# A change to a kernel

A Trainium2 kernel in raw Bass. Each change is traced through the code before it is run; then its result is given, and at the end why.

## The inputs

From the reference program:

~~~python
D_MODEL = 1024
BATCH = 1
SEQ = 512
DEPTH = 1
CHUNK = 64
EPS = 1e-6
NEG_INF = -1e30
CONV_CH = 512
CONV_K = 31
N_Q_HEADS = 8
N_KV_HEADS = 2
HEAD_DIM = 64
Q_GROUP = N_Q_HEADS // N_KV_HEADS
ATTN_WIDTH = N_Q_HEADS * HEAD_DIM
KV_WIDTH = N_KV_HEADS * HEAD_DIM
WINDOW = 128
WINDOW_CHUNKS = WINDOW // CHUNK
BAND = WINDOW_CHUNKS * CHUNK
N_BRANCH = 2
OFF_CONV = 0
OFF_Q = OFF_CONV + 2 * CONV_CH
OFF_K = OFF_Q + ATTN_WIDTH
OFF_V = OFF_K + KV_WIDTH
OFF_GATE = OFF_V + KV_WIDTH
IN_COLS = OFF_GATE + N_BRANCH * D_MODEL
PEER_HEADS = 8
PEER_NKEYS = 128
PEER_N = PEER_NKEYS * PEER_NKEYS
PEER_QDIM = 256
PEER_HALF = PEER_QDIM // 2
PEER_TOPK = 16
PEER_BLOCK = 128
N_MOD = 6
kernel_name = "hybrid_conv_swa_peer_block"
_drawn_inputs = setup_inputs
def setup_inputs(seed: int = 0) -> dict:
    key = jax.random.key(seed)
    ks = jax.random.split(key, 24)
    f32 = jnp.float32
    nrm = lambda k, shape, sc: jax.random.normal(k, shape, f32) * sc
    return {
        "x": nrm(ks[0], (BATCH, SEQ, D_MODEL), 1.0),
        "c": nrm(ks[1], (BATCH, D_MODEL), 1.0),
        "w_ada": nrm(ks[2], (DEPTH, D_MODEL, N_MOD * D_MODEL), D_MODEL ** -0.5),
        "b_ada": nrm(ks[3], (DEPTH, N_MOD * D_MODEL), 0.02),
        "g_norm1": 1.0 + nrm(ks[4], (DEPTH, D_MODEL), 0.02),
        "w_in": nrm(ks[5], (DEPTH, D_MODEL, IN_COLS), D_MODEL ** -0.5),
        "w_dw": nrm(ks[6], (DEPTH, CONV_K, CONV_CH), CONV_K ** -0.5),
        "b_dw": nrm(ks[7], (DEPTH, CONV_CH), 0.02),
        "ln_g": 1.0 + nrm(ks[8], (DEPTH, CONV_CH), 0.02),
        "ln_b": nrm(ks[9], (DEPTH, CONV_CH), 0.02),
        "w_conv_out": nrm(ks[10], (DEPTH, CONV_CH, D_MODEL), CONV_CH ** -0.5),
        "w_attn_out": nrm(ks[11], (DEPTH, ATTN_WIDTH, D_MODEL), ATTN_WIDTH ** -0.5),
        "attn_sinks": nrm(ks[12], (DEPTH, N_Q_HEADS), 0.5),
        "w_out": nrm(ks[13], (DEPTH, D_MODEL, D_MODEL), D_MODEL ** -0.5),
        "g_norm2": 1.0 + nrm(ks[14], (DEPTH, D_MODEL), 0.02),
        "w_pq": nrm(ks[15], (DEPTH, D_MODEL, PEER_HEADS * PEER_QDIM), D_MODEL ** -0.5),
        "sub_keys": nrm(ks[16], (DEPTH, PEER_HEADS, 2, PEER_NKEYS, PEER_HALF), PEER_HALF ** -0.5),
        "peer_u": nrm(ks[17], (DEPTH, PEER_N, D_MODEL), D_MODEL ** -0.5),
        "peer_v": nrm(ks[18], (DEPTH, PEER_N, D_MODEL), PEER_TOPK ** -0.5),
        "g_final": 1.0 + nrm(ks[19], (D_MODEL,), 0.02),
    }
def setup_inputs(seed=0):
    import zlib
    import numpy as np
    out = dict(_drawn_inputs(seed))
    spreads = {}
    factors = {'b_ada': 2.745,
     'g_norm1': 5.462,
     'b_dw': 6.081,
     'ln_g': 27.589,
     'ln_b': 27.118,
     'attn_sinks': 8.0,
     'g_norm2': 16.569,
     'g_final': 7.839}
    for name, (base, spread) in spreads.items():
        noise = np.random.default_rng([zlib.crc32(name.encode()), seed]).standard_normal(out[name].shape)
        drawn = base * np.exp(spread * noise) if base else spread * noise
        out[name] = jnp.asarray(drawn.astype(out[name].dtype))
    for name, factor in factors.items():
        out[name] = (out[name] * factor).astype(out[name].dtype)
    return out
~~~

## The kernel

This version passes the check below. Parts that the changes do not touch are left out, as marked.

~~~python
import math
import numpy as np
import concourse.bass as bass
from concourse import mybir
from contextlib import ExitStack
P = 128
D = 1024
T = 512
KT = D // P
TB = T // P
CT = 4
TAPS = 31
TAPS_BEFORE = 11
HEADS = 8
HD = 64
PAIRS = HEADS // 2
KEYS = 256
PH = 8
NK = 128
TOPK = 16
SLOTS = PH * TOPK
ROWBUF = 8
EPS = 1e-6
DB = TB - 1
DT = DB * P
XT = NK
HT = 32
PIECES = DT // HT
PRING = 3
EARLY = XT // 8
BODY = 16
LATE = BODY - BODY // 8
TURNS = XT // BODY
R_CONV, R_GATE, R_PROJ, R_WOUT, R_PQ, ROUNDS = 0, 1, 3, 4, 5, 7
MODS = 6
CAND = 65
N_RMS1 = 0
N_CONV = 1
N_QKV = N_CONV + 2 * CT
N_LN = N_QKV + 6
N_PROJ = N_LN + 2
N_WOUT = N_PROJ + 2 * KT - 4
N_RMS2 = N_WOUT + KT
N_PQ = N_RMS2 + 1
N_LIST = N_PQ + 2 * PH
BANKS = 4
def build(nc, stream, wada, wqkv, skT, xT, cols, rows, biasd, identd, puT, pu, pv, gmat, hsave, out):
    f32, f32r, i32, u32 = mybir.dt.float32, mybir.dt.float32r, mybir.dt.int32, mybir.dt.uint32
    ALU, ACT, AX = mybir.AluOpType, mybir.ActivationFunctionType, mybir.AxisListType
    NEG = -3.0e38
    with ExitStack() as ctx:
        def sb(name, shape, dt=f32):
            return ctx.enter_context(nc.sbuf_tensor(name, shape, dt))
        def sem(name):
            return ctx.enter_context(nc.semaphore(name))
# ... lines 56 to 63 left out
        bias = low[:, 2 * D:4 * D].rearrange("p (h k) -> p h k", k=KEYS)
# ... lines 65 to 68 left out
        ones = sb("ones", [P, P])
# ... lines 70 to 95 left out
        iotan = sb("iotan", [P, NK])
# ... lines 97 to 101 left out
        gates = front.enter_context(nc.sbuf_tensor("gates", [P, 2 * KT, T], f32))
        PADT = T + TAPS - 1
        WORK = CT * PADT + CT * T + 2 * T + PAIRS * T + T
        W = front.enter_context(nc.sbuf_tensor("work", [P, WORK], f32))
# ... lines 106 to 125 left out
        Q = mid[:, :]
        qh = Q[:, 0:4 * T].rearrange("p (e s t) -> p e s t", e=2, s=2)
        sc = Q[:, 4 * T:4 * T + 2 * 8 * NK].rearrange("p (e r n) -> p e r n", e=2, r=8)
        o1 = 4 * T + 2 * 8 * NK
        sc2 = Q[:, o1:o1 + 8 * NK].rearrange("p (r n) -> p r n", r=8)
        o1 += 8 * NK
        cand, cand2 = (Q[:, o1 + e * 512:o1 + e * 512 + TB * CAND].rearrange("p (b n) -> p b n", b=TB) for e in range(2))
        hot = low[:, 2 * D:4 * D].rearrange("p (s b k a) -> p s b k a", s=2, b=TB, k=TOPK)
# ... lines 134 to 145 left out
        g2row = stats[:, :]
        early = mid[:, 0:EARLY * DT].rearrange("p (n t) -> p n t", n=EARLY)
        piece = big[:, 4 * D:16 * D].rearrange("p (a i t) -> p a i t", a=PRING, i=NK)
        ohj = low[:, 0:2 * D].rearrange("p (s j) -> p s j", j=NK)
        ohi = low[:, 2 * D:4 * D].rearrange("p (s j) -> p s j", j=NK)
        lists = att[:, 0:3 * DT].rearrange("p (q t) -> p q t", q=3)
        uraw = big[:, 0:2 * D].rearrange("p (s f) -> p s f", s=2)
        vraw = big[:, 4 * D:8 * D].rearrange("p (s a f) -> p s a f", s=2, a=2)
        row = big[:, 8 * D:16 * D].rearrange("p (s f) -> p s f", f=D)
        acc = low[:, 0:2 * D].rearrange("p (a d) -> p a d", a=2)
        yout = row[:, 1:1 + TB, :]
        graw = att[:, 0:8 * DT].rearrange("p (s h a t) -> p s h a t", s=2, h=PIECES, a=4)
        gel = att[:, 8 * DT:10 * DT].rearrange("p (s t) -> p s t", s=2)
        ps = ctx.enter_context(nc.psum_tensor("ps", [P, 8, 512], f32))
        PT_B, O_B = ps[:, 6, :], ps[:, 7, :]
        MOD = ps[:, 7, 0:MODS * KT]
# ... lines 162 to 170 left out
        ada_used, macc_ready = sem("ada_used"), sem("macc_ready")
        consts = sem("consts")
        cond_ready = sem("cond_ready")
        tile_done = sem("tile_done")
        bank_free = [sem(f"bank_free{b}") for b in range(BANKS)]
        mod_done = sem("mod_done")
        mod_ready = sem("mod_ready")
        sq_ready, sq_used = sem("sq_ready"), sem("sq_used")
        scaled = sem("scaled")
        n_ready = sem("n_ready")
        gate_done, gate_taken = sem("gate_done"), sem("gate_taken")
        gates_ready = sem("gates_ready")
        s_done, s_biased = sem("s_done"), sem("s_biased")
        nmx_ready, exp_done, p_ready = sem("nmx_ready"), sem("exp_done"), sem("p_ready")
        pt_done, pt_ready = sem("pt_done"), sem("pt_ready")
        o_done, o_ready = sem("o_done"), sem("o_ready")
        dve_step = sem("dve_step")
        dve_turn = sem("dve_turn")
        y_ready, yc_ready, yn_ready, silu_ready = sem("y_ready"), sem("yc_ready"), sem("yn_ready"), sem("silu_ready")
        merged = sem("merged")
        attn_projected, attn_merged = sem("attn_projected"), sem("attn_merged")
        sc_done, sc_ready, sc_free = sem("sc_done"), sem("sc_ready"), sem("sc_free")
        pos_ready, sel_free = sem("pos_ready"), sem("sel_free")
        pool_step = sem("pool_step")
        sm_in, sm_exp = sem("sm_in"), sem("sm_exp")
        list_in = sem("list_in")
        xhi_ready, xlo_ready = sem("xhi_ready"), sem("xlo_ready")
        oh_ready, oh_used, g_taken = sem("oh_ready"), sem("oh_used"), sem("g_taken")
        piece_out = [sem(f"piece_out{k}") for k in range(PRING)]
        side_done, side_free = sem("side_done"), sem("side_free")
        h_saved, h_here = [sem(f"h_saved{e}") for e in range(2)], sem("h_here")
        u_here, v_here, g_here = ([sem(f"{w}_here{e}") for e in range(2)] for w in "uvg")
        ulo_early = sem("ulo_early")
        uhi_ready, ulo_ready, vhi_ready, vlo_ready = (sem(f"{w}_ready") for w in ("uhi", "ulo", "vhi", "vlo"))
        u_done, v_done = sem("u_done"), sem("v_done")
        gel_ready, a_ready, ahi_ready, alo_ready = (sem(f"{w}_ready") for w in ("gel", "a", "ahi", "alo"))
        idx_ready = sem("idx_ready")
        slot_copied, pool_turn = sem("slot_copied"), sem("pool_turn")
        row_here = [sem(f"row_here{b}") for b in range(ROWBUF)]
        row_used = sem("row_used")
        dots_ready, gelu_ready = sem("dots_ready"), sem("gelu_ready")
        y_sum, y_sq, y_std, y_out = sem("y_sum"), sem("y_sq"), sem("y_std"), sem("y_out")
        def freed(eng, n):
            eng.wait_ge(bank_free[n % BANKS], n // BANKS + 1)
        block = ctx.enter_context(nc.Block())
        @block.sync
        def _(sp):
            sp.dma_start(colv[:, :], cols).then_inc(small_here, 16)
            def load_round(r, wait):
                for s in range(4):
                    if wait:
                        sp.wait_ge(pair_begun, r * 4 + s - 2)
                    sp.dma_start(wring[:, s, :, :, :].rearrange("p a b c -> p (a b c)"),
                                 stream[bass.ds(r * 4 + s, 1), :, :].rearrange("a p f -> (a p) f")
                                 ).then_inc(w_here[s], 16)
            def load_ada(g, wait):
                for e in range(4):
                    if wait:
                        sp.wait_ge(ada_used, g * 4 + e - 3)
                    sp.dma_start(aring[:, e, :], wada[bass.ds(g * 4 + e, 1), :, :].rearrange("a p f -> (a p) f")
                                 ).then_inc(ada_here[e], 16)
            load_ada(0, False)
            sp.dma_start(hT, xT).then_inc(x_here, 16)
            with sp.Fori(1, 2 * KT // 4) as g:
                load_ada(g, True)
            load_round(0, False)
            sp.dma_start(mid[:, :], wqkv).then_inc(qkvw_here, 16)
            with sp.Fori(2 * KT // 4, MODS * KT // 4) as g:
                load_ada(g, True)
            sp.dma_start(ident[:, :], identd).then_inc(late_here, 16)
            sp.dma_start(rowv[:, :], rows).then_inc(late_here, 16)
            sp.wait_ge(ada_used, MODS * KT)
            sp.dma_start(bias, biasd).then_inc(late_here, 16)
            sp.dma_start(skw, skT).then_inc(late_here, 16)
            with sp.Fori(1, ROUNDS) as r:
                load_round(r, True)
            sp.wait_ge(tile_done, N_LIST)
            def load_u(n, e):
                sp.dma_start(uraw[:, e, :], puT[bass.ds(n, 1), :, :].rearrange("a p f -> (a p) f")
                             ).then_inc(u_here[e], 16)
            for n in range(2):
                load_u(n, n)
            def piece_to_dram(r, k):
                sp.wait_ge(g_taken, r * 24 + 8 * (k + 1) + 4)
                sp.dma_start(gmat[bass.ds(r * PRING + k, 1), :, :].rearrange("a p f -> (a p) f"),
                             piece[:, k, :, :].rearrange("p i t -> p (i t)")).then_inc(piece_out[k], 16)
            with sp.Fori(0, PIECES // PRING) as r:
                for i, k in enumerate((None, 0, 1, 2)):
                    sp.wait_ge(ulo_early, r * 4 + i + 1)
# ... lines 260 to 262 left out
            def load_v(g, e):
                sp.wait_ge(vlo_ready, g * BODY + 2 * e + 2)
                sp.dma_start(vraw[:, e % 2, :, :],
                             pv[bass.ds((g * BODY + 2 * e) * P, 2 * P), :].rearrange("(a p) f -> p a f", p=P)
                             ).then_inc(v_here[e % 2], 16)
            def load_g(g, q):
                sp.wait_ge(a_ready, g * BODY + 4 * q + 4)
                sp.dma_start(graw[:, q % 2, :, :, :].rearrange("p h a t -> p h (a t)"),
                             gmat[:, :, bass.ds((g * BODY + 4 * q) * HT, 4 * HT)].rearrange("h p f -> p h f")
                             ).then_inc(g_here[q % 2], 16)
            def load_turn(g, last=False):
                i = 0
                for e in range(BODY // 2):
                    if e % 2 == 0:
                        load_g(g, e // 2)
                    load_v(g, e)
                    for _ in range(1 if e % 4 == 3 else 2):
                        if not (last and i >= LATE - 2):
                            sp.wait_ge(ulo_ready, g * LATE + i + 1)
                            load_u(g * LATE + (EARLY + 2 + i), i % 2)
                        i += 1
            for k in range(PRING):
                sp.wait_ge(piece_out[k], 16 * (PIECES // PRING + 1))
            sp.wait_ge(ulo_early, EARLY + 1)
            with sp.Fori(0, TURNS - 1) as g:
                load_turn(g)
            for e in range(2):
# ... lines 290 to 296 left out
            sp.wait_ge(out_done, 16 * TB)
        @block.gpsimd
        def _(pool):
            nc.gpsimd.memset(ones[:, :], 1.0).then_inc(consts, 1)
            nc.gpsimd.memset(eps[:, :], EPS).then_inc(consts, 1)
            nc.gpsimd.memset(u[:, :, 0:TAPS - 1], 0.0).then_inc(consts, 1)
            nc.gpsimd.iota(iotan[:, :], pattern=[[1, NK]], base=0, channel_multiplier=0,
                           allow_small_or_imprecise_dtypes=True).then_inc(consts, 1)
            for k in range(KT):
                pool.wait_ge(xhi_ready, k + 1)
                nc.gpsimd.tensor_tensor(xs[:, 1, k, :], nT[:, k, P:T], xs[:, 0, k, :].bitcast(f32), ALU.subtract
                                        ).then_inc(xlo_ready, 1)
            nc.gpsimd.memset(zeros[:, :], 0.0).then_inc(consts, 1)
            nc.gpsimd.sem_inc(sel_free, 1)
            STEPS = 9
            with pool.Fori(0, PH // 2) as h2:
                for e in range(2):
                    n = [e * STEPS]
                    h = h2 * 2 + e
                    def pstep(ins):
                        n[0] += 1
                        ins.then_inc(pool_step, 1)
                        pool.wait_ge(pool_step, h2 * (2 * STEPS) + n[0])
                        nc.gpsimd.sem_inc(pool_turn, 1)
                    pool.wait_ge(pos_ready, h + 1)
                    for half, dst in enumerate((isel, jsel)):
                        x = hot[:, half]
                        pstep(nc.gpsimd.tensor_tensor(x, x, vidf[e][:, :, half, :].unsqueeze(2)
                                                      .broadcast_to([P, TB, TOPK, TOPK]), ALU.mult))
                        for w in (8, 4, 2):
                            pstep(nc.gpsimd.tensor_tensor(x[:, :, :, 0:w], x[:, :, :, 0:w], x[:, :, :, w:2 * w],
                                                          ALU.add))
                        i = nc.gpsimd.tensor_tensor(dst[:, :, bass.ds(h, 1), :].rearrange("p b a k -> p b (a k)"),
                                                    x[:, :, :, 0], x[:, :, :, 1], ALU.add)
                        if half == 0:
                            pstep(i)
                        else:
                            i.then_inc(sel_free, 1)
            def rest_early(n, e):
                pool.wait_ge(uhi_ready, n + 1)
                nc.gpsimd.sem_inc(pool_turn, 1)
                nc.gpsimd.tensor_tensor(Us[:, e, 1, :], uraw[:, e, :], Us[:, e, 0, :].bitcast(f32), ALU.subtract
                                        ).then_inc(ulo_early, 1)
            with pool.Fori(0, EARLY // 2) as n2:
                for e in range(2):
                    rest_early(n2 * 2 + e, e)
            rest_early(EARLY, 0)
            def fetch(table, k0, r0, wait):
                for s in range(ROWBUF):
                    if wait:
                        pool.wait_ge(row_used, k0 + (r0 - ROWBUF + s + 1))
                    nc.gpsimd.tensor_copy(islot[:, s:s + 1], eidx[:, bass.ds(k0 + s, 1)]).then_inc(slot_copied, 1)
                    pool.wait_ge(slot_copied, k0 + (r0 + s + 1))
                    nc.gpsimd.sem_inc(pool_turn, 1)
                    nc.gpsimd.indirect_dma_start(
                        out=row[:, s, :], out_offset=None, in_=table,
                        in_offset=bass.IndirectOffsetOnAxis(ap=islot[:, s:s + 1], axis=0)).then_inc(row_here[s], 16)
            pool.wait_ge(idx_ready, 1)
            for k in range(PRING):
                pool.wait_ge(piece_out[k], 16 * (PIECES // PRING + 1))
            fetch(pu, 0, 0, False)
            with pool.Fori(1, SLOTS // ROWBUF) as group:
                fetch(pu, group * ROWBUF, 0, True)
            with pool.Fori(0, SLOTS // ROWBUF) as group:
                fetch(pv, group * ROWBUF, SLOTS, True)
        @block.tensor
        def _(pe):
            def bank(n):
                if n >= BANKS:
                    pe.wait_ge(bank_free[n % BANKS], n // BANKS)
                return ps[:, n % BANKS, :]
            def column_sums(n, sq0, count):
                o = bank(n)
                for k in range(count):
                    pe.wait_ge(sq_ready, sq0 + k + 1)
                    mm = nc.tensor.matmul(o, ones[:, :], sq[:, (sq0 + k) % 2, :], start=(k == 0), stop=(k == count - 1))
                    mm.then_inc(sq_used if k < count - 1 else tile_done, 1)
            def modulation(q):
                pe.wait_ge(macc_ready, q + 1)
                for c in range(KT):
                    mm = nc.tensor.matmul((MOD if q < 2 else MOD2)[:, q * KT + c:q * KT + c + 1], macc[:, q, c * P:(c + 1) * P], ones[:, 0:1],
                                          start=True, stop=True)
                return mm
            def product(o, lhs, rhs, count=KT, begins=False, need=None):
                for k in range(count):
                    if need is not None:
                        pe.wait_ge(n_ready, need + k + 1)
                    mm = nc.tensor.matmul(o, lhs(k), rhs(k), start=(k == 0), stop=(k == count - 1))
                    if begins and k == 0:
                        mm.then_inc(pair_begun, 1)
                return mm
# ... lines 388 to 406 left out
            for j in range(2, 6):
                freed(pe, N_QKV + j)
            pe.wait_ge(late_here, 64)
            def att_scores(a):
# ... lines 411 to 423 left out
            def gate_tile(a):
                s, j = a % 8 // 2, a % 2
                if j == 0:
                    pe.wait_ge(w_here[s], (a // 8 + R_GATE + 1) * 16)
                if a >= 2:
                    pe.wait_ge(gate_taken, a - 1)
                mm = product(ps[:, 4 + a % 2, :], lambda k: wring[:, s, j, k, :], lambda k: nT[:, k, :], begins=j == 0)
                mm.then_inc(gate_done, 1)
# ... lines 432 to 467 left out
            def attn_projection(d):
                if d == 0:
                    pe.wait_ge(gate_taken, 2 * KT)
                    pe.wait_ge(o_ready, TB)
                if d % 2 == 0:
                    pe.wait_ge(w_here[d // 2], (R_PROJ + 1) * 16)
                mm = product(ps[:, 4 + d, :], lambda k: wring[:, d // 2, d % 2, CT + k, :], lambda k: attnT[:, k, :], CT)
                mm.then_inc(attn_projected, 1)
# ... lines 476 to 499 left out
            def transposed(i, src, b, half):
                pe.wait_ge(side_free, i - 1)
                for q in range(4):
                    mm = nc.tensor.transpose(ps[:, 6 + i % 2, q * P:(q + 1) * P],
                                             src[:, 4 * half + q, b * P:(b + 1) * P], ident[:, :])
                mm.then_inc(side_done, 1)
            for r in range(2):
                for s in range(4):
# ... lines 508 to 514 left out
                    if r == s == 0:
                        pe.wait_ge(mod_ready, 4)
                        for half in range(2):
                            for q in range(4):
                                mm = nc.tensor.matmul(ps[:, 6 + half, q * P:(q + 1) * P], ones[:, :],
                                                      diag[:, 4 * half + q, :], start=True, stop=True)
                            mm.then_inc(side_done, 1)
# ... lines 522 to 524 left out
                    for b in range(TB):
                        for half in range(2):
                            mm = nc.tensor.matmul(
                                ps[:, 4 + b // 2, ((b % 2) * 2 + half) * NK:((b % 2) * 2 + half + 1) * NK],
                                qh[:, s % 2, half, b * P:(b + 1) * P],
                                skw[:, bass.ds(r * 8 + 2 * s + half, 1), :].rearrange("p a n -> p (a n)"),
                                start=True, stop=True)
                    mm.then_inc(sc_done, 1)
# ... lines 533 to 537 left out
            for q, src in enumerate((isel, jsel, gw)):
                o = bank(N_LIST + q)
                for b in range(DB):
                    mm = nc.tensor.transpose(o[:, b * P:(b + 1) * P],
                                             src[:, b + 1, :, :].rearrange("p h k -> p (h k)"), ident[:, :])
                mm.then_inc(tile_done, 1)
            for q in range(3):
                freed(pe, N_LIST + q)
            pe.wait_ge(side_free, 2 * TB + 4)
            nc.tensor.sem_inc(oh_used, 4)
            def hidden(n, e, early=False):
                if early:
                    pe.wait_ge(ulo_early, n + 1)
                else:
                    pe.wait_ge(ulo_ready, n - (EARLY - 1))
                pe.wait_ge(gel_ready, n + 1)
                for k in range(KT):
                    hi, lo = (Us[:, e, w, k * P:(k + 1) * P] for w in range(2))
                    for a, b in ((hi, 0), (hi, 1), (lo, 0)):
                        mm = nc.tensor.matmul(ps[:, 6 + e, 0:DT], a, xs[:, b, k, :],
                                              start=(k == 0 and a is hi and b == 0), stop=(k == KT - 1 and a is lo))
                mm.then_inc(u_done, 1)
            pe.wait_ge(xlo_ready, KT)
            with pe.Fori(0, PIECES // PRING) as it:
                for i in range(24):
                    c = i % 4
                    pe.wait_ge(oh_ready, it * 24 + i + 1)
                    pe.wait_ge(g_taken, it * 24 + i + 1)
                    for t in range(4):
                        mm = nc.tensor.matmul(ps[:, c, t * P:(t + 1) * P], ohj[:, 4 * c + t, :], ohi[:, 4 * c + t, :],
                                              start=True, stop=True)
                    mm.then_inc(oh_used, 1)
                    if i % 6 == 2:
                        hidden(it * 4 + i // 6, i // 6 % 2, True)
            def output(o, e, last=False):
                pe.wait_ge(alo_ready, o + (1 + 3))
                pe.wait_ge(vlo_ready, o + (1 + 4))
                for b in range(DB):
                    hi, lo = (As[:, e, w, b * P:(b + 1) * P] for w in range(2))
                    for a, w in ((hi, 0), (hi, 1), (lo, 0)):
                        for half in range(2):
                            mm = nc.tensor.matmul(ps[:, 2 * b + half, :], a, Vs[:, e, w, half * T:(half + 1) * T],
                                                  start=False, stop=(last and a is lo))
                    if last or b == DB - 1:
                        mm.then_inc(v_done, 1)
            def dense_turn(g, last=False):
                for d in range(BODY):
                    nxt = d + 1
                    if nxt % 8 != 7 and not (last and nxt == BODY):
                        i = nxt - nxt // 8
                        hidden(g * LATE + (EARLY + i), i % 2)
                    output(g * BODY + d, d % 2, last and d == BODY - 1)
            hidden(EARLY, 0, True)
            pe.wait_ge(g_taken, PIECES * 8 + 4)
            pe.wait_ge(consts, 5)
            for b in range(2 * DB):
                nc.tensor.matmul(ps[:, b, :], zeros[:, :], gfin[:, 0:T], start=True, stop=False)
            with pe.Fori(0, TURNS - 1) as g:
                dense_turn(g)
            dense_turn(TURNS - 1, True)
        @block.scalar
        def _(act):
# ... lines 600 to 602 left out
            def squares(src, n0, used, count, need):
                for k in range(count):
                    need(k)
                    if k >= 2:
                        act.wait_ge(sq_used, used + k - 1)
                    f(sq[:, (n0 + k) % 2, :], src(k), ACT.Square).then_inc(sq_ready, 1)
            def root(n, count):
                act.wait_ge(tile_done, n + 1)
                f(std, ps[:, n % BANKS, :], ACT.Sqrt, bias=eps[:, 0:1], scale=1.0 / count
                  ).then_inc(bank_free[n % BANKS], 1)
            def modulate(stage, shift0):
                for k in range(KT):
                    act.wait_ge(scaled, stage * KT + k + 1)
                    f(nT[:, k, :], nT[:, k, :], ACT.Identity, scale=coef[:, stage, k:k + 1],
                      bias=mod[:, shift0 + k:shift0 + k + 1]).then_inc(n_ready, 1)
            act.wait_ge(x_here, 16)
            squares(lambda k: hT[:, k, :], 0, 0, KT, lambda k: None)
# ... lines 620 to 623 left out
            for m in range(CT):
                n = N_CONV + 2 * m + 1
                act.wait_ge(tile_done, n + 1)
                if m >= 2:
                    freed(act, n - 5)
                f(sg[:, m % 2, :], ps[:, n % BANKS, :], ACT.Sigmoid).then_inc(bank_free[n % BANKS], 1)
            for j in range(6):
                n = N_QKV + j
                act.wait_ge(tile_done, n + 1)
                dst = (qT[:, j, :] if j < 4 else kT[:, :] if j == 4 else
                       vtok[:, :, :].rearrange("p b d -> p (b d)"))
                f(dst, ps[:, n % BANKS, :], ACT.Copy, scale=HD ** -0.5 if j < 4 else 1.0
                  ).then_inc(bank_free[n % BANKS], 1)
            def att_evac(a):
                b = a // PAIRS
                act.wait_ge(pt_done, a + 1)
                s0 = P if b == 0 else 0
                view = lambda t: t.rearrange("p (e k) -> p e k", e=2)[:, :, s0:KEYS]
                f(view(ptsb[:, a % 2, :, :].rearrange("p c q -> p (c q)")), view(PT_B), ACT.Copy).then_inc(pt_ready, 1)
                if a % PAIRS == PAIRS - 1:
                    act.wait_ge(o_done, b + 1)
                    f(attnT[:, :, b * P:(b + 1) * P], O_B.rearrange("p (m q) -> p m q", m=PAIRS), ACT.Copy
                      ).then_inc(o_ready, 1)
            def gate_evac(a):
                act.wait_ge(gate_done, a + 1)
                f(gates[:, a, :], ps[:, 4 + a % 2, :], ACT.Copy).then_inc(gate_taken, 1)
            for a in range(TB * PAIRS):
# ... lines 651 to 654 left out
                for e in range(2):
                    f(pexp[:, a % 2, e, c0:KEYS], ssb[:, a % 2, e, c0:KEYS], ACT.Exp, bias=nmx[:, a % 2, e:e + 1],
                      accum_out=rs[:, a % 2, e:e + 1])
                f(es[:, a % 2, :], mx[:, a % 2, :], ACT.Exp).then_inc(exp_done, 1)
# ... lines 659 to 665 left out
            for m in range(CT):
                act.wait_ge(yn_ready, m + 1)
                f(y[:, m, :], y[:, m, :], ACT.Silu, scale=ln_g[:, m:m + 1], bias=ln_b[:, m:m + 1]).then_inc(silu_ready, 1)
            act.wait_ge(gate_taken, TB * PAIRS)
            for j in (0, 2, 1, 3):
                f(gates[:, 4 * j:4 * j + 4, :], gates[:, 4 * j:4 * j + 4, :], ACT.Sigmoid).then_inc(gates_ready, 1)
            squares(lambda k: hT[:, k, :], KT + CT, KT + CT - 2, KT, lambda k: freed(act, N_WOUT + k))
            root(N_RMS2, D)
            act.wait_ge(mod_ready, 3)
# ... lines 675 to 678 left out
            for half in range(2):
                act.wait_ge(side_done, half + 1)
                f(g2row[:, half * T:(half + 1) * T], ps[:, 6 + half, :], ACT.Copy).then_inc(side_free, 1)
            nc.scalar.sem_inc(sc_ready, 1)
            nc.scalar.sem_inc(sc_free, 2)
            for e in range(2):
                nc.scalar.sem_inc(h_saved[e], 16)
            with act.Fori(0, PH // 2) as h2:
                h = h2 * 2
                for e in range(2):
# ... lines 689 to 700 left out
                    act.wait_ge(side_free, h + e + 3)
                    act.dma_start(hsave[:, bass.ds((h + e) * T, T)], n_tok[:, e * T:(e + 1) * T]).then_inc(h_saved[e], 16)
            for half in range(2):
                act.wait_ge(side_done, 3 + 2 * TB + half)
# ... lines 705 to 707 left out
            f(gw[:, :, :, :], gw[:, :, :, :], ACT.Exp).then_inc(sm_exp, 1)
            for q in range(3):
                n = N_LIST + q
                act.wait_ge(tile_done, n + 1)
                f(lists[:, q, :], ps[:, n % BANKS, 0:DT], ACT.Copy).then_inc(bank_free[n % BANKS], 1)
            def round_u(n, e, g):
                act.wait_ge(u_here[e], g * 16 + 16)
                act.wait_ge(u_done, n + 1)
                f(Us[:, e, 0, :], uraw[:, e, :], ACT.Copy).then_inc(uhi_ready, 1)
            act.wait_ge(xlo_ready, KT)
            nc.scalar.sem_inc(u_done, 2)
            nc.scalar.sem_inc(gel_ready, 2)
            round_u(0, 0, 0)
            nc.scalar.sem_inc(g_taken, 4)
            for k in range(PRING):
                nc.scalar.sem_inc(piece_out[k], 16)
            with act.Fori(0, PIECES // PRING) as it:
                for i in range(24):
                    c, k = i % 4, i // 8
                    if i % 6 == 1:
                        j = i // 6
                        round_u(it * 4 + (j + 1), (j + 1) % 2, it * 2 + (j + 1) // 2)
                    if i % 8 == 0:
                        act.wait_ge(piece_out[k], it * 16 + 16)
                    act.wait_ge(oh_used, it * 24 + (i + 1 + 4))
                    f(piece[:, k, :, i % 8 * 4:i % 8 * 4 + 4].rearrange("p i t -> p t i"),
                      ps[:, c, :].rearrange("p (t i) -> p t i", t=4), ACT.Copy).then_inc(g_taken, 1)
                    if i % 6 == 2:
                        j = i // 6
                        act.wait_ge(u_done, it * 4 + (j + 1 + 2))
                        f(early[:, bass.ds(it * 4 + j, 1), :].rearrange("p a t -> p (a t)"), ps[:, 6 + j % 2, 0:DT],
                          ACT.Gelu).then_inc(gel_ready, 1)
            nc.scalar.sem_inc(ulo_ready, 1)
            nc.scalar.sem_inc(alo_ready, 3)
            nc.scalar.sem_inc(v_done, 2)
            nc.scalar.sem_inc(vlo_ready, 4)
            nc.scalar.sem_inc(a_ready, 8)
            def dense_turn(g, last=False):
                for d in range(BODY):
                    o = g * BODY + d
                    nxt = d + 1
                    if nxt % 8 != 7 and not (last and nxt == BODY):
                        i = nxt - nxt // 8
                        round_u(g * LATE + (EARLY + i), i % 2, g * (LATE // 2) + (EARLY + i) // 2)
                    if d % 8 != 7:
                        i = d - d // 8
                        act.wait_ge(u_done, g * LATE + (EARLY + i + 1 + 2))
                        before = 3 if d % 8 < 2 else 2
                        act.wait_ge(alo_ready, o + (1 + 3 - before))
                        f(gel[:, i % 2, :], ps[:, 6 + i % 2, 0:DT], ACT.Gelu).then_inc(gel_ready, 1)
                    act.wait_ge(v_here[d // 2 % 2], g * (BODY * 4) + (d // 4 + 1) * 16)
                    act.wait_ge(v_done, o + 1)
                    f(Vs[:, d % 2, 0, :], vraw[:, d // 2 % 2, d % 2, :], ACT.Copy).then_inc(vhi_ready, 1)
            with act.Fori(0, TURNS // 2) as g:
                dense_turn(g)
            act.wait_ge(dots_ready, SLOTS // ROWBUF)
            f(act_w[:, :], dots[:, :], ACT.Gelu).then_inc(gelu_ready, 1)
            with act.Fori(TURNS // 2, TURNS - 1) as g:
                dense_turn(g)
            dense_turn(TURNS - 1, True)
            for b in range(TB):
                act.wait_ge(y_sum, b + 1)
                f(row[:, 0, :], yout[:, b, :], ACT.Square, accum_out=ssum[:, b:b + 1]).then_inc(y_sq, 1)
                act.wait_ge(y_sq, b + 1)
                f(sstd[:, b:b + 1], ssum[:, b:b + 1], ACT.Sqrt, bias=eps[:, 0:1], scale=1.0 / D).then_inc(y_std, 1)
        @block.vector
        def _(dve):
            v = nc.vector
            count = [0]
            def step(ins):
                count[0] += 1
                ins.then_inc(dve_step, 1)
            def settled():
                dve.wait_ge(dve_step, count[0])
            def scale_rows(stage, between=None):
                n = N_RMS2 if stage else N_RMS1
                freed(dve, n)
                step(v.reciprocal(rstd, std))
                settled()
                for k in range(KT):
                    if stage and k == 0:
                        dve.wait_ge(gate_done, 2 * KT)
                    v.tensor_tensor(nT[:, k, :], hT[:, k, :], rstd, ALU.mult).then_inc(scaled, 1)
                    if between and k == 3:
                        between()
            def take_mod(done, c0, c1):
                dve.wait_ge(mod_done, done)
                return v.tensor_tensor(mod[:, c0:c1], (MOD if done == 1 else MOD2)[:, c0:c1], b_ada[:, c0:c1], ALU.add)
            dve.wait_ge(cond_ready, 1)
            def modulation(q):
                for k in range(KT):
# ... lines 799 to 807 left out
                    else:
                        i.then_inc(macc_ready, 1)
                        dve.wait_ge(macc_ready, q + 1)
                        v.sem_inc(ada_used, 1)
            def first_coefficients():
                step(take_mod(1, 0, 2 * KT))
                settled()
                v.scalar_tensor_tensor(coef[:, 0, :], mod[:, KT:2 * KT], 1.0, g1, ALU.add, ALU.mult
                                       ).then_inc(mod_ready, 1)
# ... lines 817 to 831 left out
            def att_norm(a):
                c0 = P if a < PAIRS else 0
                dve.wait_ge(exp_done, a + 1)
                step(v.tensor_tensor(den[:, a % 2, :], rs[:, a % 2, :], es[:, a % 2, :], ALU.add))
                settled()
                step(v.reciprocal(rden[:, a % 2, :], den[:, a % 2, :]))
                settled()
                for e in range(2):
                    i = v.tensor_scalar(pexp[:, a % 2, e, c0:KEYS], pexp[:, a % 2, e, c0:KEYS],
                                        rden[:, a % 2, e:e + 1], None, ALU.mult)
                i.then_inc(p_ready, 1)
# ... lines 843 to 859 left out
            for a in range(TB * PAIRS):
                m = a % PAIRS
                c0 = P if a < PAIRS else 0
                S = ps[:, 2 * (a % 2):2 * (a % 2) + 2, :]
# ... lines 864 to 892 left out
            for m in range(CT):
                v.tensor_tensor(y[:, m, :], y[:, m, :], rstd, ALU.subtract).then_inc(yc_ready, 1)
            freed(dve, N_LN + 1)
            step(v.reciprocal(rstd, std))
# ... lines 897 to 934 left out
            def hstep(ins, h):
                per[0] += 1
                ins.then_inc(dve_step, 1)
            def hsettled(h, e, k):
                dve.wait_ge(dve_step, h * k + base + per[0])
                v.sem_inc(dve_turn, 1)
            STEPS = 72
            with dve.Fori(0, PH // 2) as h2:
                h = h2 * 2
                per[0] = 0
                for e in range(2):
# ... lines 946 to 968 left out
                    for s in range(5):
                        na, nb = min(1 << s, TOPK - (1 << s) + 1), TOPK >> s
                        a0 = (1 << s) - 1
                        hstep(v.tensor_tensor(
                            cand[:, :, 16 * s:16 * s + na * nb].rearrange("p t (a b) -> p t a b", a=na),
                            vals[:, :, 0, a0:a0 + na].unsqueeze(3).broadcast_to([P, TB, na, nb]),
                            vals[:, :, 1, 0:nb].unsqueeze(2).broadcast_to([P, TB, na, nb]), ALU.add), h)
                    hsettled(h, e, STEPS)
                    v.tensor_copy(vidf[e], vidx).then_inc(sc_free, 1)
# ... lines 978 to 988 left out
                    for b in range(TB):
                        hstep(v.max_index(out=pos[:, b, 8:16], in_max=best[:, b, 8:16], in_values=cand2[:, b, :]), h)
                    hstep(v.tensor_copy(bests[:, :, bass.ds(h + e, 1), :].rearrange("p b a k -> p b (a k)"),
                                        best[:, :, :]), h)
                    hsettled(h, e, STEPS)
# ... lines 994 to 1003 left out
                    for half in range(2):
                        i = v.tensor_tensor(hot[:, half].rearrange("p b k a -> p (b k) a"),
                                            posa[:, half].rearrange("p b k -> p (b k)").unsqueeze(2)
                                            .broadcast_to([P, TB * TOPK, TOPK]),
                                            iotan[:, 1 - half:1 - half + TOPK].unsqueeze(1)
                                            .broadcast_to([P, TB * TOPK, TOPK]), ALU.is_equal)
                    i.then_inc(pos_ready, 1)
                assert per[0] == 2 * STEPS, per
            count[0] = base + PH * STEPS
            dve.wait_ge(pos_ready, PH)
            v.tensor_tensor(gw, bests, bests[:, :, :, 0:1].broadcast_to([P, TB, PH, TOPK]), ALU.subtract
                            ).then_inc(sm_in, 1)
            dve.wait_ge(sm_exp, 1)
            gv = gw.rearrange("p b h k -> p (b h) k")
            step(v.tensor_reduce(gsum[:, :], gv, axis=AX.X, op=ALU.add))
            settled()
            step(v.reciprocal(gsum[:, :], gsum[:, :]))
            settled()
            dve.wait_ge(sel_free, PH + 1)
            v.tensor_tensor(gv, gv, gsum[:, :].unsqueeze(2).broadcast_to([P, TB * PH, TOPK]), ALU.mult
                            ).then_inc(list_in, 1)
            v.scalar_tensor_tensor(eidx[:, :], isel[:, 0, :, :].rearrange("p h k -> p (h k)"), float(NK),
                                   jsel[:, 0, :, :].rearrange("p h k -> p (h k)"), ALU.mult, ALU.add
                                   ).then_inc(idx_ready, 1)
            for q in range(3):
                freed(dve, N_LIST + q)
            with dve.Fori(0, DT // 16) as it:
                for c in range(4):
                    dve.wait_ge(oh_used, it * 4 + c + 1)
                    v.tensor_tensor(ohj[:, 4 * c:4 * c + 4, :], iotan[:, :].unsqueeze(1).broadcast_to([P, 4, NK]),
                                    lists[:, 1, bass.ds(it * 16 + 4 * c, 4)].unsqueeze(2).broadcast_to([P, 4, NK]),
                                    ALU.is_equal)
                    for t in range(4):
                        tok = it * 16 + 4 * c + t
                        i = v.tensor_scalar(ohi[:, 4 * c + t, :], iotan[:, :], lists[:, 0, bass.ds(tok, 1)],
                                            lists[:, 2, bass.ds(tok, 1)], ALU.is_equal, ALU.mult)
                    i.then_inc(oh_ready, 1)
            def rest_u(n, e):
                dve.wait_ge(uhi_ready, n + 1)
                v.tensor_tensor(Us[:, e, 1, :], uraw[:, e, :], Us[:, e, 0, :].bitcast(f32), ALU.subtract
                                ).then_inc(ulo_ready, 1)
            def weigh(g, d):
                o, a = g * BODY + d, d % 2
                if d % 8 == 7:
                    act_t = early[:, bass.ds(g * 2 + d // 8, 1), :].rearrange("p a t -> p (a t)")
                else:
                    i = d - d // 8
                    dve.wait_ge(gel_ready, g * LATE + (EARLY + i + 1 + 2))
                    act_t = gel[:, i % 2, :]
                dve.wait_ge(g_here[d // 4 % 2], g * 32 + (d // 8 + 1) * 16)
                ga = act_t.rearrange("p (h t) -> p h t", h=PIECES)
                v.tensor_tensor(ga, ga, graw[:, d // 4 % 2, :, d % 4, :], ALU.mult).then_inc(a_ready, 1)
                dve.wait_ge(v_done, o + 1)
                dve.wait_ge(a_ready, o + (1 + 8))
                v.sem_inc(dve_turn, 1)
                v.tensor_copy(As[:, a, 0, :], act_t).then_inc(ahi_ready, 1)
                dve.wait_ge(ahi_ready, o + 1)
                v.tensor_tensor(As[:, a, 1, :], act_t, As[:, a, 0, :].bitcast(f32), ALU.subtract
                                ).then_inc(alo_ready, 1)
                dve.wait_ge(vhi_ready, o + 1)
                v.tensor_tensor(Vs[:, a, 1, :], vraw[:, d // 2 % 2, d % 2, :], Vs[:, a, 0, :].bitcast(f32), ALU.subtract
                                ).then_inc(vlo_ready, 1)
            def dot(g, s):
                dve.wait_ge(row_here[s], (g + 1) * 16)
                v.tensor_tensor_reduce(out=row[:, s, :], in0=row[:, s, :], in1=n_tok, scale=1.0, scalar=0.0,
                                       op0=ALU.mult, op1=ALU.add, accum_out=dot1[:, s:s + 1]).then_inc(row_used, 1)
            def dots_out(g):
                dve.wait_ge(row_used, g * ROWBUF + ROWBUF)
                v.tensor_copy(dots[:, bass.ds(g * ROWBUF, ROWBUF)], dot1[:, :]).then_inc(dots_ready, 1)
                dve.wait_ge(dots_ready, g + 1)
            def add_row(g, s):
                dve.wait_ge(row_here[s], (g + 1) * 16)
                dve.wait_ge(row_used, g * ROWBUF + (s - 1))
                v.scalar_tensor_tensor(acc[:, s % 2, :], row[:, s, :],
                                       act_w[:, bass.ds(g * ROWBUF + (s - SLOTS), 1)],
                                       acc[:, s % 2, :], ALU.mult, ALU.add).then_inc(row_used, 1)
            def dense_turn(g, rows, last=False):
                for d in range(BODY):
                    nxt = d + 1
                    if nxt % 8 != 7 and not (last and nxt == BODY):
                        i = nxt - nxt // 8
                        rest_u(g * LATE + (EARLY + i), i % 2)
                    weigh(g, d)
                    for s in (2 * (d % 4), 2 * (d % 4) + 1):
                        rows(g * 4 + d // 4, s)
                    if rows is dot and d % 4 == 3:
                        dots_out(g * 4 + d // 4)
            with dve.Fori(0, TURNS // 2) as g:
                dense_turn(g, dot)
            step(v.memset(acc[:, 0, :], 0.0))
# ... lines 1094 to 1096 left out
            settled()
            with dve.Fori(TURNS // 2, TURNS - 1) as g:
                dense_turn(g, add_row)
            dense_turn(TURNS - 1, add_row, True)
# ... lines 1101 to 1104 left out
            def residual(b):
                if b >= 1:
                    dve.wait_ge(v_done, XT + 1 + b)
                src = acc[:, 0, :] if b == 0 else ps[:, 2 * b - 2:2 * b, :].rearrange("p h d -> p (h d)")
                step(v.tensor_tensor(yout[:, b, :], src, g2row, ALU.mult))
                settled()
                v.tensor_tensor(yout[:, b, :], yout[:, b, :], h_tok[:, b, :], ALU.add).then_inc(y_sum, 1)
            def norm(b):
                dve.wait_ge(y_std, b + 1)
                step(v.reciprocal(srstd[:, b:b + 1], sstd[:, b:b + 1]))
                settled()
                v.scalar_tensor_tensor(yout[:, b, :], yout[:, b, :], srstd[:, b:b + 1], gfin, ALU.mult, ALU.mult
                                       ).then_inc(y_out, 1)
# ... lines 1118 to 1124 left out
def slope_bias():
    slopes = (2.0 ** (-8.0 * np.arange(1, HEADS + 1) / HEADS)).astype(np.float32)
    q = np.arange(P)[:, None] + P
    k = np.arange(KEYS)[None, :]
    chunk = k // HD - q // HD
    seen = (chunk == 0) | (chunk == -1)
    dist = np.abs(q - k).astype(np.float32)
    order = [m + PAIRS * e for m in range(PAIRS) for e in range(2)]
    return np.stack([np.where(seen, -slopes[h] * dist, np.float32(-1e30)) for h in order], 1).astype(np.float32)
def tiles(w):
    n = w.shape[1] // P
    return w.reshape(-1, P, n, P).transpose(2, 1, 0, 3).reshape(n, P, -1)
def kernel(x, c, w_ada, b_ada, g_norm1, w_in, w_dw, b_dw, ln_g, ln_b, w_conv_out, w_attn_out, attn_sinks, w_out,
# ... lines 1138 to 1141 left out
    A = np.asarray
# ... lines 1143 to 1167 left out
    aps = [nc.dram_tensor(k, a.shape, _mybir.dt.from_np(a.dtype), kind="ExternalInput").ap() for k, a in arrays.items()]
    out = nc.dram_tensor("out", (T, D), _mybir.dt.float32, kind="ExternalOutput").ap()
    gmat = nc.dram_tensor("gmat", (PIECES, P, NK * HT), _mybir.dt.float32, kind="Internal").ap()
    hsave = nc.dram_tensor("hsave", (P, TB * D), _mybir.dt.float32, kind="Internal").ap()
# ... lines 1172 to 1175 left out
~~~

## The check

Each version is built for the chip and then run in the instruction-level simulator with its race detector on. The run must end, and the outputs must be finite and agree with the reference within bounds. A version can fail by a data race, a semaphore race, a deadlock, NaN or inf, wrong values, a read of memory that it has not written, or a refusal by the build. The simulator fills memory that was never written with NaN and refuses most reads of bytes that still belong to an earlier tile. The race detector takes semaphore waits and drains, with what follows from them, as order. Queue order serves between TensorE's matmuls and transposes, except in the row-tile case below; on another engine it does not order a compute instruction's write after an earlier compute instruction's read, whatever the distance. It also counts as data races, when nothing orders them, two engines on one PSUM bank and 32-partition quadrant, reads included; two matmuls from different row tiles of one tiling mode into one bank and quadrant; and two Pool instructions in which different Q7 cores both read or both write the same 16 partitions, the cores being counted from each operand's start partition. A wait on an engine's compute instruction covers its earlier compute instructions. Most reads of SBUF or PSUM bytes last written under another tensor's name are refused, padding included.

## Change 1, to the kernel above

~~~diff
--- before.py
+++ after.py
@@ -195,6 +195,7 @@
         sm_in, sm_exp = sem("sm_in"), sem("sm_exp")
         list_in = sem("list_in")
         xhi_ready, xlo_ready = sem("xhi_ready"), sem("xlo_ready")
+        diff_ready, squared, ohj_ready = sem("diff_ready"), sem("squared"), sem("ohj_ready")
         oh_ready, oh_used, g_taken = sem("oh_ready"), sem("oh_used"), sem("g_taken")
         piece_out = [sem(f"piece_out{k}") for k in range(PRING)]
         side_done, side_free = sem("side_done"), sem("side_free")
@@ -337,10 +338,23 @@
                 nc.gpsimd.sem_inc(pool_turn, 1)
                 nc.gpsimd.tensor_tensor(Us[:, e, 1, :], uraw[:, e, :], Us[:, e, 0, :].bitcast(f32), ALU.subtract
                                         ).then_inc(ulo_early, 1)
-            with pool.Fori(0, EARLY // 2) as n2:
-                for e in range(2):
-                    rest_early(n2 * 2 + e, e)
-            rest_early(EARLY, 0)
+            def difference(it, i):
+                pool.wait_ge(oh_used, it * 24 + i + 1)
+                nc.gpsimd.sem_inc(pool_turn, 1)
+                nc.gpsimd.tensor_tensor(ohj[:, 12:16, :], iotan[:, :].unsqueeze(1).broadcast_to([P, 4, NK]),
+                                        lists[:, 1, bass.ds(it * 96 + 4 * i, 4)].unsqueeze(2).broadcast_to([P, 4, NK]),
+                                        ALU.subtract).then_inc(diff_ready, 1)
+            rest_early(0, 0)
+            for q in range(3):
+                freed(pool, N_LIST + q)
+            with pool.Fori(0, PIECES // PRING) as it:
+                for i in range(3, 24, 4):
+                    difference(it, i)
+                    if i < 12:
+                        j = (i + 1) // 4
+                        rest_early(it * 4 + j, j % 2)
+                    if i == 19:
+                        rest_early(it * 4 + 4, 0)
             def fetch(table, k0, r0, wait):
                 for s in range(ROWBUF):
                     if wait:
@@ -562,6 +576,8 @@
                 for i in range(24):
                     c = i % 4
                     pe.wait_ge(oh_ready, it * 24 + i + 1)
+                    if c == 3:
+                        pe.wait_ge(ohj_ready, it * 6 + i // 4 + 1)
                     pe.wait_ge(g_taken, it * 24 + i + 1)
                     for t in range(4):
                         mm = nc.tensor.matmul(ps[:, c, t * P:(t + 1) * P], ohj[:, 4 * c + t, :], ohi[:, 4 * c + t, :],
@@ -732,6 +748,11 @@
                     act.wait_ge(oh_used, it * 24 + (i + 1 + 4))
                     f(piece[:, k, :, i % 8 * 4:i % 8 * 4 + 4].rearrange("p i t -> p t i"),
                       ps[:, c, :].rearrange("p (t i) -> p t i", t=4), ACT.Copy).then_inc(g_taken, 1)
+                    if c == 1:
+                        act.wait_ge(diff_ready, it * 6 + i // 4 + 1)
+                        f(ohj[:, 12:16, :], ohj[:, 12:16, :], ACT.Square).then_inc(squared, 1)
+                        act.wait_ge(squared, it * 6 + i // 4 + 1)
+                        f(ohj[:, 12:16, :], ohj[:, 12:16, :], ACT.Relu, scale=-1.0, bias=ones[:, 0:1]).then_inc(ohj_ready, 1)
                     if i % 6 == 2:
                         j = i // 6
                         act.wait_ge(u_done, it * 4 + (j + 1 + 2))
@@ -1030,9 +1051,10 @@
             with dve.Fori(0, DT // 16) as it:
                 for c in range(4):
                     dve.wait_ge(oh_used, it * 4 + c + 1)
-                    v.tensor_tensor(ohj[:, 4 * c:4 * c + 4, :], iotan[:, :].unsqueeze(1).broadcast_to([P, 4, NK]),
-                                    lists[:, 1, bass.ds(it * 16 + 4 * c, 4)].unsqueeze(2).broadcast_to([P, 4, NK]),
-                                    ALU.is_equal)
+                    if c < 3:
+                        v.tensor_tensor(ohj[:, 4 * c:4 * c + 4, :], iotan[:, :].unsqueeze(1).broadcast_to([P, 4, NK]),
+                                        lists[:, 1, bass.ds(it * 16 + 4 * c, 4)].unsqueeze(2).broadcast_to([P, 4, NK]),
+                                        ALU.is_equal)
                     for t in range(4):
                         tok = it * 16 + 4 * c + t
                         i = v.tensor_scalar(ohi[:, 4 * c + t, :], iotan[:, :], lists[:, 0, bass.ds(tok, 1)],
~~~

### Trace

1. Hunks in the order of the diff.
- Semaphores: `diff_ready`, `squared` and `ohj_ready` are new.
- Pool: the 17 `rest_early` calls are redistributed. One comes first, then three `freed` waits on `bank_free`, then a 4-trip loop of `difference(it, i)` for i = 3, 7, 11, 15, 19, 23, with `rest_early` between. `difference` reads `iotan` and `lists[:, 1]` and writes `ohj[:, 12:16, :]`.
- PE: at c == 3 it also waits on `ohj_ready`.
- ACT: at c == 1 it squares `ohj[:, 12:16, :]` in place, then applies `Relu(1 - x)` in place, with `ones[:, 0:1]` as bias.
- DVE: the `is_equal` into `ohj` is dropped at c == 3; `ohi` and `oh_ready` stay.

2. Trip counts. `DT` = 384, `PIECES` = 12 and `PRING` = 3, so Pool, PE and ACT make 4 trips of 24 groups, 96 in all. DVE makes 384/16 = 24 trips of 4, also 96. Group it*24+i starts at token it*96+4*i, which is the index in `difference`. For it=0, i=3 that is 12, where DVE's c=3 formula gave 0*16+12. For it=2, i=11 it is 236 = 14*16+12, and group 59 is DVE trip 14, c=3. For it=3, i=23 it is 380, ending at 383. These agree.

3. Is the new value the same one-hot? `iotan` holds 0..127. For an integer index the difference is 0 or at least 1 in size. Square gives 0 or at least 1, and `scale=-1.0, bias=ones` gives 1 or at most 0. Relu leaves 1 or 0. The old equality also relied on integer indices. The views of `low` take plain arithmetic as `acc` and `hot`, with no bitcast, unlike `Us`, so ACT reads ordinary fp32. Values are equal.

4. Operand legality. Pool reads and writes SBUF only: `low`, `att` and `iotan`. Subtract on Pool is already used for `Us`, and broadcast inputs for `hot`. All operands have 128 partitions and shape [P,4,NK]. The ACT bias is a [P,1] fp32 pointer in SBUF, a form the Trainium skill's ScalarE page allows. No tensor is added, so space does not grow.

5. Is `lists` written before Pool reads it? ACT's copies end in `.then_inc(bank_free[n % BANKS], 1)`. `N_LIST` is 1+8=9, 15, 17, 29, 37, 38, 54. Pool waits for 54, 55, 56: bank 2 ≥ 14, bank 3 ≥ 14, bank 0 ≥ 15. These are the waits that PE and DVE make, and the list copies are the last printed increments of `bank_free` for those banks. The first `rest_early(0, 0)` needs `uhi_ready` 1 from `round_u(0, 0, 0)`, which ACT issues after the list copies, so no cycle arises there.

6. Are `iotan` and `ones` ordered? Pool wrote both at its start, then waited on its own `pool_step` many times; a wait on an engine's compute instruction covers its earlier compute instructions, so `iotan` is settled for Pool. ACT waits on `diff_ready`, a later Pool instruction, which covers the memset of `ones`.

7. Does `difference` overwrite `ohj[:, 12:16, :]` too early? It waits `oh_used` ≥ it*24+i+1. PE adds 4 first, so group i−4 must have finished: i=3, it=0 needs 4, met by `nc.tensor.sem_inc(oh_used, 4)`; i=7 needs 8, which is group 3 done; it=1, i=3 needs 28, which is group 23 done. The first use follows old contents of `low`, whose exact tenants are partly in omitted lines. Pool has itself waited for the list copies, behind PE's transposes, hence behind PE's earlier reads, and the sem_inc follows PE's waits on `freed` and `side_free`. Older DVE writes to that quarter were replaced throughout, so DVE no longer touches it until `acc`.

8. Pool to ACT to PE. ACT at i=1 waits `diff_ready` ≥ it*6+1, at i=21 ≥ it*6+6; Pool's six differences per trip supply exactly these. Square increments `squared`, and ACT waits for it before Relu, so the in-place RAW, WAR and WAW are ordered. PE at i=3 waits `ohj_ready` ≥ it*6+1, at i=23 ≥ it*6+6, the matching Relu. The next difference follows PE's matmul, which followed Relu, so ACT's accesses are also behind it. Each new semaphore has one incrementing engine, so no wait can be met by a different engine's count.

9. Does `oh_ready` still mean enough? At c=3 its last `ohi` instruction carries it, and `ohj` has its own wait. At c<3 the equality is earlier on DVE than the signalling instruction and is covered.

10. `rest_early` coverage. n = 0, then it*4+1, +2, +3 after i=3, 7, 11, and it*4+4 after i=19. That is 1+16 = 17, with e = 0,1,0,1,0 equal to n%2. The final `hidden(EARLY, 0, True)` and Sync's `EARLY + 1` need 17: supplied. `uhi_ready` n+1 implies ACT passed `u_done`, so overwriting `Us[:, e, 1, :]` is behind `hidden(n-2)`.

11. Can ACT and Pool block each other? ACT issues `round_u` at i=1, 7, 13, 19 for n=1, 2, 3, 4 (plus it*4).
- ACT i=5 needs difference 7, behind `rest_early(1)`, fed by ACT i=1.
- ACT i=9 needs difference 11, behind `rest_early(2)`, fed by ACT i=7.
- ACT i=13 needs difference 15, behind `rest_early(3)`. `round_u(3)` is at the start of i=13, before the wait on `diff_ready`: this is the tightest place, and it closes.
- ACT i=17 needs difference 19, with nothing between.
- ACT i=21 needs difference 23, behind `rest_early(4)`, fed at i=19.
- The next trip's i=1 needs difference 3, with nothing between.
Each difference needs group i−4, while ACT at i−2 has already seen group i−2 complete.

12. PE against these. ACT at i waits for group i only, and PE at c=3 needs ACT's step two groups earlier. PE's `g_taken` wait is for group i−4. `hidden` at i=2, 8, 14, 20 needs `rest_early(0..3)`, queued behind differences up to 11, which need group 7 at most; `round_u(3)` at ACT i=13 needs `hidden(1)` at PE i=8, and `round_u(4)` at i=19 needs `hidden(2)` at i=14. No cycle.

13. Sync. Its waits on `ulo_early` r*4+1..4 are met by `rest_early(0..3)` of the trip. The three lines after that wait are left out; by the names used, piece stores and `load_u` go there. With loads even after pieces, load 3 needs groups through 7 and is used at ACT i=13; load 4 needs groups through 15, used at i=19; load 5 needs all 24, used in the next trip. These fit the new pacing.

14. Later reuse of `lists`: `graw` overlays it. `load_g` waits `a_ready`, first raised by ACT's `sem_inc(a_ready, 8)` after its loop; ACT waited `diff_ready` 24 at it=3, i=21, so Pool's last read is behind that. `acc` over `ohj` is cleared by DVE after turns that wait on later ACT and PE work. Pool's `fetch` still waits the `piece_out` totals, after its loop.

15. No fault remains. The riskiest new access is Pool's write of `ohj[:, 12:16, :]` over slots that PE reads and ACT rewrites; `pool.wait_ge(oh_used, it * 24 + i + 1)`, together with PE's `ohj_ready` wait, closes it. The riskiest wait is ACT's at i=13, closed by the `round_u(3)` at the start of i=13. The forecast is a pass, with small residue for the omitted lines.

Verdict before the run: it passes the check (chance of passing: 90 in 100).

### Result

The version passed the check.

## Why change 1 passed

A near version deadlocked:

~~~text
DeadlockException: Deadlock detected!
simulate(): machine quiescent with 7 timeline(s) still parked — deadlock:
  Core 0: ACT waits for PL, PL waits for ACT.
  The program has branches, so an instruction said to be still to come may never run.
  Core 0: ACT is stuck at I-4681 (Activation, kernel.py:753): diff_ready (Sem161) is 4 and must be >= 5. PL I-777 (TensorTensor, kernel.py:344) adds 1 on each pass of its loop, and PL is stuck in that loop at I-839; 5 more instructions would add to it.
[cut]
~~~

From that version to this one:

~~~diff
--- before.py
+++ after.py
@@ -351,5 +351,5 @@
                 for i in range(3, 24, 4):
                     difference(it, i)
-                    if i < 16:
+                    if i < 12:
                         j = (i + 1) // 4
                         rest_early(it * 4 + j, j % 2)
~~~

The delicate spot is Pool's ordering of `rest_early` against `difference`, because ACT both feeds and consumes Pool. `rest_early(it * 4 + 4, 0)` waits `uhi_ready` ≥ it*4+5, which ACT raises only in `round_u` at i=19. Before that, at i=17, ACT waits `diff_ready` ≥ it*6+5, raised by difference 19. So that call must stand after difference 19. `if i < 12` keeps i=15 out of the general branch, and `if i == 19:` issues the call at the right place.

With `if i < 16`, i=15 gives j=4, and Pool asks for `uhi_ready` 5 after only differences 3, 7, 11 and 15. ACT is then at i=17 with four differences counted. The message shows this: `diff_ready (Sem161) is 4 and must be >= 5`, with "ACT waits for PL, PL waits for ACT". It does not print the wait at I-839; that this is the wait on `uhi_ready` is likely, and the code gives it.

The deciding rule comes from the code: each engine passes its own waits in program order, so two crossed waits never clear. Data order holds separately: `oh_used` guards Pool's overwrite, `diff_ready` and `squared` order ACT's steps, and `ohj_ready` orders PE's read.

The trace in hindsight. The forecast was right. Step 11 decided it: difference 19 has "nothing between" it and difference 15, and difference 23 follows `rest_early(4)`, fed at ACT i=19. The near version puts a call exactly into that empty place and stops. 

Recounted: `N_LIST` 54; freed values 14, 14 and 15; 17 early rests; 24 differences; group 59 at token 236. Step 13 rested on left-out lines, assuming the order of piece stores and loads; step 7 partly on the unseen earlier tenants of `low`, and step 3 on its unseen dtype. The pass settles these for the check only; no chip run is shown.

To carry over. When work in a loop is moved to an engine that also serves the consumer, place each call by the consumer's own wait order: a call fed at a later consumer step must not precede the result that the consumer needs at an earlier step.
